# A change to a kernel

A Trainium2 kernel in raw Bass for eight cores. Each change is traced through the code before it is run; then its result is given, and at the end why.

## The inputs

From the reference program:

~~~python
D_MODEL = 1024
BATCH = 1
SEQ = 1024
DEPTH = 1
CHUNK = 64
Q_BLOCK = 128
EPS = 1e-6
A_HEADS = 8
A_HEAD_DIM = 64
A_Q_LORA = 256
A_KV_LORA = 256
IDX_HEADS = 8
IDX_DIM = 64
IDX_TOPK_MAX = 256
ATTN_SCALE = A_HEAD_DIM ** -0.5
IDX_SCALE = (IDX_HEADS * IDX_DIM) ** -0.5
B_HEADS = 4
B_HEAD_DIM = 128
B_QK = B_HEADS * B_HEAD_DIM
CONV_WIDTH = 4
REL_BUCKETS = 32
REL_MAX_DIST = 128
MEM_LEN = 256
X_HEADS = 4
X_HEAD_DIM = 128
P_HEADS = 8
N_KEYS = 128
N_EXPERTS = N_KEYS * N_KEYS
P_TOPK = 16
P_QDIM = 256
P_TOKEN_BLOCK = 128
COL_WIDTHS = (A_Q_LORA, A_KV_LORA, IDX_DIM, IDX_HEADS, B_QK, B_QK, B_QK, B_QK, B_HEADS, B_HEADS)
IN_COLS = sum(COL_WIDTHS)
MIX_WIDTH = A_HEADS * A_HEAD_DIM + B_HEADS * B_HEAD_DIM
kernel_name = 'hybrid_dsa_gdn_peer_block'
~~~

The reference program's inputs, by name, type and shape, before any split over the cores:

~~~text
x: float32 [1, 1024, 1024]
mem: float32 [1, 256, 1024]
g_mix: float32 [1, 1024]
w_in: float32 [1, 1024, 2640]
g_cq: float32 [1, 256]
g_ckv: float32 [1, 256]
g_kidx: float32 [1, 64]
w_uq: float32 [1, 256, 8, 64]
w_iq: float32 [1, 256, 8, 64]
w_uk: float32 [1, 256, 8, 64]
w_uv: float32 [1, 256, 8, 64]
rel_bias: float32 [32, 8]
conv_w: float32 [1, 4, 1536]
A_log: float32 [1, 4]
dt_bias: float32 [1, 4]
g_onorm: float32 [1, 128]
w_out: float32 [1, 1024, 1024]
g_cross: float32 [1, 1024]
g_mem: float32 [1, 1024]
wq_x: float32 [1, 1024, 4, 128]
wk_x: float32 [1, 1024, 4, 128]
wv_x: float32 [1, 1024, 4, 128]
wo_x: float32 [1, 4, 128, 1024]
g_ffn: float32 [1, 1024]
w_pq: float32 [1, 1024, 8, 256]
sub_keys: float32 [1, 8, 2, 128, 128]
u_emb: float32 [1, 16384, 1024]
v_emb: float32 [1, 16384, 1024]
g_final: float32 [1024]
~~~

## The kernel

This version passes the check below. Parts that the changes do not touch are left out, as marked.

~~~python
from contextlib import ExitStack, contextmanager
import math
import numpy as np
import concourse.bass as bass
from concourse import mybir
P = 128
CORES = 8
D_MODEL, SEQ = 1024, 1024
NT = SEQ // P
OWN = NT - 1
DK = D_MODEL // P
CHUNK = 64
EPS = 1e-6
A_HEADS, A_DIM, A_LORA = 8, 64, 256
IDX_HEADS, IDX_DIM, TOPK = 8, 64, 256
B_HEADS, B_DIM = 4, 128
B_QK = B_HEADS * B_DIM
CONV = 4
MEM, X_HEADS, X_DIM = 256, 4, 128
P_HEADS, N_KEYS, P_TOPK = 8, 128, 16
# ... lines 21 to 23 left out
NREL = 3 * P
COL_IDX = 2 * A_LORA
COL_QKV = COL_IDX + IDX_DIM + IDX_HEADS
COL_Z = COL_QKV + 3 * B_QK
# ... lines 28 to 49 left out
class Part:
    def __init__(self, nc, block):
        self.nc, self.block, self.sems = nc, block, []
    def signals(self, name, names):
        sems = {n: self.nc.alloc_semaphore(f"{name}_{n}") for n in names.split()}
        self.sems += list(sems.values())
        return sems
# ... lines 57 to 66 left out
    def then(self, ins):
        self.n += 1
        ins.then_inc(self.sem, 1)
        self.eng.wait_ge(self.sem, self.base + self.n)
# ... lines 71 to 77 left out
def after(eng, ends):
    for sem, value in ends:
        eng.wait_ge(sem, value)
def keep_busy(pe, bank, ident, n):
    for _ in range(n):
        pe.matmul(bank.rearrange("p (a n) -> p a n", n=P), lhsT=ident, rhs=bcast(ident, 1, 4), start=True, stop=True)
def product(pe, out, lhsT, rhs, chunks):
    for k in range(chunks):
        (lh, ll), (rh, rl) = lhsT(k), rhs(k)
        pe.matmul(out, lhsT=lh, rhs=rh, start=(k == 0), stop=False)
# ... lines 88 to 94 stand in the diff
    x_tiles = [OWN, *range(OWN)]
    tiles = [("x", t) for t in x_tiles] + [("mem", t) for t in range(MT)]
    N = len(tiles)
    place = {tile: n for n, tile in enumerate(tiles)}
    cols = lambda i: slice(i * W, (i + 1) * W)
    pieces = [("q", 0, w_in[:, :, 0:W]), ("z", 0, w_in[:, :, COL_Z:COL_Z + W]), ("k", 0, by_k("wk_x")[:, :, cols(0)]), ("k", 1, by_k("wk_x")[:, :, cols(1)]),
              ("v", 0, by_k("wv_x")[:, :, cols(0)]), ("z", 1, w_in[:, :, COL_Z + W:COL_Z + 2 * W]), ("v", 1, by_k("wv_x")[:, :, cols(1)])]
    jobs = [("lat", 0), ("lat", 1), ("lat", 2), ("lat", 3), ("piece", 0), ("lat", 4), ("lat", 5), ("piece", 1), ("lat", 6), ("lat", 7), *(("piece", j) for j in range(2, len(pieces)))]
    NJ, SLOTS = len(jobs), 4
    job_of = {job: i for i, job in enumerate(jobs)}
    HALF_K = DK // 2
    with ExitStack() as ctx:
        sb = lambda n, sh, dt=F32: ctx.enter_context(nc.sbuf_tensor(n, sh, dt))
        turned = [sb(f"in_turned{i}", [P, DK, P])[:, :, :] for i in range(NX - 1)] + [scales.rearrange("p (k n) -> p k n", k=DK)]
# ... lines 109 to 115 stand in the diff
        lat_weight, piece_weight = sb("in_lat_weight", [P, DK * N_LAT]), sb("in_weight", [P, DK * W])
        weight = [z[:, 0:DK * W].rearrange("p (k n) -> p k n", k=DK) for z in (piece_weight, lat_weight)]
        lat_weight = lat_weight[:, :].rearrange("p (k n) -> p k n", k=DK)
        low_, high_ = sb("in_low", [P, NW, DK, W], F32R), sb("in_high", [P, NW, DK, W], F32R)
# ... lines 120 to 126 stand in the diff
        half_k = lambda i: slice(i * HALF_K, (i + 1) * HALF_K)
        split_of = lambda n: tuple(half[:, :, toks(tiles[n][1])] for half in ((hT, hL) if tiles[n][0] == "x" else (memH, memL)))
        sum_of = lambda n: (psm[:, 0:1], psb[:, 0:1], psb[:, 512:513])[n % 3]
        is_k = [kind == "piece" and pieces[which][0] == "k" for kind, which in jobs]
        def wait_evac(eng, i):
            if is_k[i]:
                eng.wait_ge(s["k_evac"], sum(is_k[:i + 1]))
            else:
                eng.wait_ge(s["evac"], i + 1 - sum(is_k[:i + 1]))
        @block.sync
        def _(sp):
            def load_turned(n):
                kind, t = tiles[n]
                if n >= NX:
                    sp.wait_ge(s["lowed"], n - NX + 1)
                sp.dma_start(turned[n % NX], a[f"{kind}_turned"][t]).then_inc(s[f"turned_loaded{n % NX}"], 16)
            sp.dma_start(gain[:, :, :], a["g_in"]).then_inc(s["gain_loaded"], 16)
# ... lines 144 to 148 left out
            sp.dma_start(*loads[0]).then_inc(s["ident_loaded"], 16)
            for dst, src in loads[1:]:
                sp.dma_start(dst, src).then_inc(s["rest_loaded"], 16)
            sp.wait_ge(s["rest_loaded"], 16 * (len(loads) - 1))
        @block.gpsimd
        def _(pool):
            def load_piece(j):
                if j >= NW:
                    pool.wait_ge(s["piece_low"], j - NW + 1)
                elif j == 1:
                    pool.wait_ge(s["lat_low"], 2)
                pool.dma_start(weight[j % NW], pieces[j][2]).then_inc(s[f"piece_loaded{j % NW}"], 16)
            def invert(n):
                pool.wait_ge(s["meaned"], n + 1)
                pool.tensor_tensor(rinv[:, n:n + 1], rinv[:, n:n + 1], power[:, :], ALU.pow).then_inc(s["inverted"], 1)
            pool.memset(ones[:, :], 1.0)
            pool.memset(power[:, :], -0.5).then_inc(s["power_ready"], 1)
            pool.wait_ge(s["power_ready"], 1)
            pool.wait_ge(s["lat_high"], 2)
# ... lines 168 to 183 left out
        def _(pe):
            def spread(n, out):
                return pe.matmul(out, lhsT=rinv[:, n:n + 1].to_broadcast([P, P]), rhs=ident, start=True, stop=True)
            def sum_up(n):
                if n == 0:
                    pe.wait_ge(s["power_ready"], 1)
                else:
                    wait(pe, s["meaned"], n - 2)
                pe.wait_ge(s["reduced"], n + 1)
                pe.matmul(sum_of(n), lhsT=sums[:, n % NS], rhs=ones[:, :], start=True, stop=True).then_inc(s["summed"], 1)
            def latents(n, out):
                at = toks(tiles[n][1])
                pe.wait_ge(s["high"], n + 1)
                for k in range(DK):
                    if n == 0 and k % HALF_K == 0:
                        pe.wait_ge(s["lat_high"], k // HALF_K + 1)
                    pe.matmul(out, lhsT=hT[:, k, at], rhs=lat_high[:, k, :], start=(k == 0), stop=False)
                pe.wait_ge(s["lowed"], n + 1)
# ... lines 202 to 204 left out
                for k in range(DK):
                    if n == 0 and k % HALF_K == 0:
                        pe.wait_ge(s["lat_low"], k // HALF_K + 1)
                    last = pe.matmul(out, lhsT=hT[:, k, at], rhs=lat_low[:, k, :], start=False, stop=(k == DK - 1))
                return last
            def piece(j, out):
                kind, high, low = pieces[j][0], high_[:, j % NW], low_[:, j % NW]
# ... lines 212 to 220 left out
                pe.wait_ge(s["piece_high"], j + 1)
                if kind in "kv":
                    pe.wait_ge(s["lowed"], N)
# ... lines 224 to 226 left out
                for m in range(2 if kind in "kv" else 1):
# ... lines 228 to 230 left out
                    if m == 0 and kind == "k":
                        pe.wait_ge(s["piece_low"], j + 1)
                    for k in range(DK):
                        pe.matmul(part, lhsT=lhs_low(m)(k), rhs=rhs_high(m)(k), start=False, stop=False)
                    if m == 0 and kind != "k":
                        pe.wait_ge(s["piece_low"], j + 1)
# ... lines 237 to 239 left out
            for i, (kind, which) in enumerate(jobs):
# ... lines 241 to 243 left out
                if kind == "lat":
                    last = latents(which, slot[:, 0:N_LAT])
                else:
                    last = piece(which, slot)
                last.then_inc(s["mm"], 1)
                if i == job_of["piece", 2]:
                    pe.wait_ge(s["ident_loaded"], 16)
                    pe.wait_ge(s["inverted"], N)
                    for m in range(MT):
                        last = spread(place["mem", m], psm[:, toks(m)])
                    last.then_inc(s["mem_spread"], 1)
# ... lines 255 to 262 stand in the diff
            def squares(n):
                act.wait_ge(s[f"turned_loaded{n % NX}"], 16 * (n // NX + 1))
                if n >= 2:
                    act.wait_ge(s["reduced"], n - 1)
                act.activation(squares_[:, n % 2], turned[n % NX], ACT.Square).then_inc(s["squared"], 1)
            def lat_split(i):
                act.wait_ge(s[f"lat_loaded{i}"], 16)
                act.activation(lat_high[:, half_k(i), :], lat_weight[:, half_k(i), :], ACT.Copy).then_inc(s["lat_high"], 1)
            def piece_high(j):
                act.wait_ge(s[f"piece_loaded{j % NW}"], 16 * (j // NW + 1))
                if j >= NW:
                    act.wait_ge(s["mm"], job_of["piece", j - NW] + 1)
                act.activation(high_[:, j % NW], weight[j % NW], ACT.Copy).then_inc(s["piece_high"], 1)
            def high(n):
                act.wait_ge(s["gained"], n + 1)
                act.activation(split_of(n)[0], turned[n % NX], ACT.Copy).then_inc(s["high"], 1)
            def token_squares(src, scale, to):
                nonlocal squared
                if squared:
                    act.wait_ge(s["tok_squared"], squared)
                act.activation(tok_junk[:, 0:src.shape[1]], src, ACT.Square, scale=scale, accum_out=ssq[:, to:to + 1]).then_inc(s["tok_squared"], 1)
                squared += 1
            def latents_out(n):
                i, t = job_of["lat", n], tiles[n][1]
                act.wait_ge(s["mm"], i + 1)
                act.wait_ge(s["inverted"], n + 1)
                src, scale = psl[:, i % SLOTS, :], rinv[:, n:n + 1]
                token_squares(src[:, 0:A_LORA], scale, t)
                token_squares(src[:, L_IDX:L_W], scale, NT + 1 + t)
                act.activation(lat[:, t, :], src[:, 0:N_LAT], ACT.Copy, scale=scale).then_inc(s["evac"], 1)
            def piece_out(j):
                i, (kind, m, _) = job_of["piece", j], pieces[j]
                act.wait_ge(s["mm"], i + 1)
                src, own = psl[:, i % SLOTS, :], rinv[:, place["x", OWN]:place["x", OWN] + 1]
                if kind == "q":
                    token_squares(src[:, 0:A_LORA], own, NT)
                    act.activation(cq[:, :], src[:, 0:A_LORA], ACT.Copy, scale=own).then_inc(s["evac"], 1)
                elif kind == "z":
                    act.activation(zs[:, m * W:(m + 1) * W], src[:, 0:W], ACT.Silu, scale=own).then_inc(s["evac"], 1)
                else:
                    act.wait_ge(s["inverted"], N)
# ... lines 304 to 306 left out
                    last.then_inc(s["evac"], 1)
# ... lines 308 to 332 left out
            high(7)
            squares(8)
            piece_high(2)
            latents_out(5)
            high(8)
            squares(9)
            high(9)
            piece_high(3)
# ... lines 341 to 343 left out
            act.wait_ge(s["mem_spread"], 1)
            act.activation(mem_scales[:, :], psm[:, 0:MEM], ACT.Copy).then_inc(s["mem_scales"], 1)
            act.wait_ge(s["x_spread"], 1)
            act.activation(scales, psb[:, :], ACT.Copy)
            piece_high(4)
            piece_high(5)
            piece_high(6)
# ... lines 351 to 357 stand in the diff
            def gained(n):
                dve.wait_ge(s["squared"], n + 1)
                of = gain[:, 0 if tiles[n][0] == "x" else 1, :]
                dve.tensor_tensor(turned[n % NX], turned[n % NX], bcast(of, 2, P), ALU.mult).then_inc(s["gained"], 1)
            def reduced(n):
                if n >= NS:
                    dve.wait_ge(s["summed"], n - NS + 1)
                dve.tensor_reduce(sums[:, n % NS], squares_[:, n % 2].rearrange("p k n -> p n k"), AX.X, ALU.add).then_inc(s["reduced"], 1)
            def mean(n):
                dve.wait_ge(s["summed"], n + 1)
                dve.tensor_scalar(rinv[:, n:n + 1], sum_of(n), 1.0 / D_MODEL, EPS, ALU.mult, ALU.add).then_inc(s["meaned"], 1)
            def low(n):
                dve.wait_ge(s["high"], n + 1)
                high, low = split_of(n)
                dve.tensor_tensor(low, turned[n % NX], high.bitcast(F32), ALU.subtract).then_inc(s["lowed"], 1)
            def lat_split(i):
                dve.wait_ge(s["lat_high"], i + 1)
                dve.tensor_tensor(lat_low[:, half_k(i), :], lat_weight[:, half_k(i), :], lat_high[:, half_k(i), :].bitcast(F32), ALU.subtract).then_inc(s["lat_low"], 1)
            def piece_low(j):
                dve.wait_ge(s["piece_high"], j + 1)
                dve.tensor_tensor(low_[:, j % NW], weight[j % NW], high_[:, j % NW].bitcast(F32), ALU.subtract).then_inc(s["piece_low"], 1)
            def keys_out(j):
                i, m = job_of["piece", j], pieces[j][1]
                dve.wait_ge(s["mm"], i + 1)
                dve.wait_ge(s["mem_scales"], 1)
                dve.tensor_tensor(xkT[:, 2 * m:2 * m + 2, :], psl[:, i % SLOTS, :].rearrange("p (i n) -> p i n", i=2), bcast(mem_scales[:, :], 1, 2), ALU.mult).then_inc(s["k_evac"], 1)
            dve.memset(epst[:, :], EPS).then_inc(s["eps_ready"], 1)
            dve.wait_ge(s["gain_loaded"], 16)
# ... lines 386 to 414 left out
            piece_low(1)
            gained(7)
            reduced(7)
            low(7)
            mean(5)
            gained(8)
            reduced(8)
            low(8)
            mean(6)
            piece_low(2)
            gained(9)
            reduced(9)
            low(9)
            mean(7)
            piece_low(3)
            mean(8)
            mean(9)
            keys_out(2)
            piece_low(4)
# ... lines 434 to 440 stand in the diff
SMALLEST_NORMAL = 1.1754943508222875e-38
class Columns:
    def __init__(self, found):
        self.f = lambda c: found[:, c:c + 1]
        self.i = lambda c: found[:, c:c + 1].bitcast(I32)
def count_above(act, s, score, junk, col, n):
    wait(act, s["guessed"], n)
    act.activation(junk, score, ACT.Sign, bias=col.f(GUESS), accum_out=col.f(COUNT)).then_inc(s["counted"], 1)
def keep_bit(dve, order, s, col, bit, n, first=0):
# ... lines 450 to 460 left out
    if bit:
        dve.tensor_scalar(i(GUESS), i(FOUND), 1 << (bit - 1), None, ALU.bitwise_or).then_inc(s["guessed"], 1)
        dve.wait_ge(s["guessed"], n + first)
def select_top(dve, order, score, adm, col, counted, wide, done):
# ... lines 465 to 479 left out
    order.then(dve.tensor_scalar(counted[0], score, f(UPPER), 0.0, ALU.is_ge, ALU.add, accum_out=f(COUNT)))
# ... lines 481 to 484 left out
    order.then(dve.tensor_scalar(counted[1], score, f(LOWER), 0.0, ALU.is_gt, ALU.add, accum_out=f(COUNT)))
# ... lines 486 to 495 left out
    dve.scalar_tensor_tensor(score, wide[0], MASKED, adm, ALU.mult, ALU.min).then_inc(done, 1)
# ... lines 497 to 503 left out
def project_delta(nc, part, a, hT, hL, scales, wc, nat, qn, ident, score, found, before):
# ... lines 505 to 510 left out
    normed = [kind != "v" for kind, _ in chunks]
    normed_to = lambda c: sum(normed[:c + 1])
    plain_to = lambda c: c + 1 - normed_to(c)
    NORMED = sum(normed)
# ... lines 515 to 519 left out
    with ExitStack() as ctx:
        sb = lambda n, sh, dt=F32: ctx.enter_context(nc.sbuf_tensor(n, sh, dt))
# ... lines 522 to 524 left out
        ssq, rinv = (sb(f"pj_{n}", [P, NORMED, NT]) for n in ("ssq", "rinv"))
        cw, power, junk = sb("pj_cw", [P, CH, CONV]), sb("pj_power", [P, NT]), sb("pj_junk", [P, SEQ])
        psn = ctx.enter_context(nc.psum_tensor("pj_psn", [P, 2, 1024], F32))
        pst = ctx.enter_context(nc.psum_tensor("pj_pst", [P, 2, 1024], F32))
# ... lines 529 to 549 left out
        def _(sp):
            after(sp, before)
# ... lines 552 to 556 left out
        def _(pe):
            after(pe, before)
            def to_token_major(c):
                if c >= 2:
                    wait_staged(pe, c - 2)
                for i, part in enumerate(parts_of(c)):
                    pe.wait_ge(s["silu_done"], parts_to(c) + i + 1)
# ... lines 564 to 570 stand in the diff
                    pe.wait_ge(s["conv_done"], parts_to(c - 1))
                for i, part in enumerate(parts_of(c)):
                    cols = slice(SEQ - QT, SEQ) if is_q[c] else part
                    out = psn[:, c % 2, part.start:part.start + cols.stop - cols.start]
                    for k in range(DK):
                        pe.matmul(out, lhsT=wch[:, c % 2, k, :], rhs=hT[:, k, cols], start=(k == 0), stop=False)
                        pe.matmul(out, lhsT=wch[:, c % 2, k, :], rhs=hL[:, k, cols], start=False, stop=False)
                    if i == 0:
                        wait_low(pe, c)
                    for k in range(DK):
                        last = pe.matmul(out, lhsT=wcl[:, c % 2, k, :], rhs=hT[:, k, cols], start=False, stop=(k == DK - 1))
# ... lines 582 to 587 left out
            keep_busy(pe, psn[:, 0, 0:512], ident, 2)
        @block.scalar
        def _(act):
# ... lines 591 to 596 left out
            def token_major_out(c):
                src = pst[:, c % 2, :].rearrange("p (t n) -> p t n", t=NT)
                if normed[c]:
                    wait(act, s["squared"], normed_to(c) - 1)
# ... lines 601 to 608 left out
                if normed[c]:
                    last.then_inc(s["squared"], 1)
            def last_tap(c, i):
# ... lines 612 to 616 left out
                act.activation(conv[:, c % 2, part], psn[:, c % 2, src], ACT.Copy, scale=cw[:, place[c], CONV - 1:CONV]).then_inc(s["tap_done"], 1)
# ... lines 618 to 645 left out
        def _(pool):
# ... lines 647 to 649 left out
            def invert(c):
                if normed[c]:
                    r, n = normed_to(c) - 1, tiles_of(c)
                    pool.wait_ge(s["squared"], r + 1)
                    order.then(pool.tensor_scalar(rinv[:, r, 0:n], ssq[:, r, 0:n], 1.0, EPS, ALU.mult, ALU.add))
                    pool.tensor_tensor(rinv[:, r, 0:n], rinv[:, r, 0:n], power[:, 0:n], ALU.pow).then_inc(s["inverted"], 1)
# ... lines 656 to 662 left out
        def _(dve):
# ... lines 664 to 667 left out
            def stage_out(c):
# ... lines 669 to 672 left out
                dve.wait_ge(s["inverted"], r + 1)
                if is_q[c]:
                    dve.tensor_scalar(qn[:, chunks[c][1], :], src[:, 0], rinv[:, r, 0:1], B_DIM ** -0.5, ALU.mult, ALU.mult).then_inc(s["key_staged"], 1)
                else:
                    dve.tensor_tensor(nat[:, :, chunks[c][1], :], src, bcast(rinv[:, r, :], 2, P), ALU.mult).then_inc(s["key_staged"], 1)
            def scale(c, i):
# ... lines 679 to 681 left out
                dve.tensor_tensor(out, out, scales[:, tokens], ALU.mult).then_inc(s["scaled"], 1)
# ... lines 683 to 686 left out
            for c in range(CH):
                for i, part in enumerate(parts_of(c)):
# ... lines 689 to 695 left out
                    for tap in reversed(range(CONV - 1)):
# ... lines 697 to 699 left out
                        else:
                            first = max(part.start, back)
# ... lines 702 to 717 left out
def shape_constants():
# ... lines 719 to 722 left out
    tri = np.stack([same & j_le_i, same, even, ~even], 1)
    row, col = i[:, None] % CHUNK, np.arange(CHUNK)[None, :]
    first_level = (row // SQUARE == col // SQUARE) & (row // SUB % 2 == 1) & (col // SUB % 2 == 0)
    rel = np.arange(NREL) - (NEAR - 1)
# ... lines 727 to 731 left out
    relhot = (b == bucket[None, :]).astype(np.float32) - (b == half - 1).astype(np.float32)
    f = lambda z: np.ascontiguousarray(z).astype(np.float32)
    return {
        "ident": f(np.eye(P)), "flip": f(np.eye(P)[::-1]), "tri": f(tri),
# ... lines 736 to 738 left out
        "submask": f(row // SUB == col // SUB),
        "subeye": f(np.broadcast_to(np.eye(SUB).reshape(1, -1), (P, SUB * SUB))),
        "relhot": f(relhot), "iota": f(np.broadcast_to(i[None, :], (P, P))),
    }
def admissible(core):
    m = np.zeros((P, SEQ), np.float32)
# ... lines 745 to 767 stand in the diff
        banks += [(lambda t, j=j: cq[:, j * P:(j + 1) * P], (0,), j, cqT[:, j, :]) for j in range(2)]
        banks += [(lambda t, j=j: lat[:, t, j * P:(j + 1) * P], range(half * 4, half * 4 + 4), 2 + j, latT[:, j, half * 512:(half + 1) * 512]) for half in range(2) for j in range(2)]
        wcol = lambda n, m: (lambda k: w[n][:, k, m * P:(m + 1) * P])
        jobs = [("w_iq", wcol("w_iq", m), lambda k: cqT[:, k, :], P, qiT[:, m, :], 1.0, 4) for m in range(4)]
        hcol = lambda n, h: (lambda k: w[n][:, k, h * A_DIM:(h + 1) * A_DIM])
        jobs += [("w_uq", wcol("w_uq", m), lambda k: cqT[:, k, :], P, None, A_DIM ** -0.5, 4) for m in range(A_HEADS // 2)]
        index_from = len(jobs)
        jobs += [("w_uk", hcol("w_uk", h), None, 512, keysT[:, h, :], 1.0, 8) for h in range(A_HEADS)]
        nj = len(jobs)
        early_bank = lambda i: 1 + i % (USED - 1)
        PAIRS = IDX_HEADS // 2
        pair_bank = lambda pair: 4 * (pair % 2)
        late_bank = lambda i: (i - index_from) % 3
# ... lines 781 to 791 stand in the diff
            sp.dma_start(a["bias_rows"], rowb[:, :]).then_inc(s["bias_stored"], 16)
            for dst, src in early:
                sp.dma_start(dst, src).then_inc(s["early_loaded"], 16)
            sp.wait_ge(s["evac"], index_from)
            by_pair = qT[:, :, :].rearrange("p (m two) n -> p m two n", two=2)
            for half in range(2):
                here, there = (slice(r * A_DIM, (r + 1) * A_DIM) for r in (half, 1 - half))
                sp.dma_start(by_pair[there, :, half], by_pair[here, :, half]).then_inc(s["queries_copied"], 16)
            sp.wait_ge(s["bias_stored"], 16)
            sp.wait_ge(s["early_loaded"], 16 * len(early))
            sp.wait_ge(s["queries_copied"], 32)
# ... lines 803 to 811 stand in the diff
            def gates():
                act.activation(beta[:, :, :], lat[:, :, L_B:L_B + B], ACT.Sigmoid).then_inc(s["beta_ready"], 1)
                act.wait_ge(s["rows_loaded"], 32)
                act.activation(alog[:, :], alog[:, :], ACT.Exp).then_inc(s["alog_done"], 1)
                act.wait_ge(s["dt_added"], 1)
                act.activation(size[:, :, :], gate[:, :, :], ACT.Abs).then_inc(s["abs_done"], 1)
                act.wait_ge(s["abs_done"], 1)
                act.activation(soft[:, :, :], size[:, :, :], ACT.Exp, scale=-1.0).then_inc(s["negexp_done"], 1)
# ... lines 820 to 830 left out
            for h in range(H):
                act.wait_ge(s["index_mm"], h // 2 + 1)
                if h >= 3:
                    act.wait_ge(s["relu_used"], h - 2)
                at = pair_bank(h // 2) + 2 * (h % 2)
                act.activation(dots_[:, h % 3, :], ps[:, at:at + 2, :].rearrange("p a n -> p (a n)"), ACT.Relu).then_inc(s["relu_done"], 1)
                if h % 2:
                    next(steps, None)
            for i in range(index_from, nj):
                name, lhsT, rhs, width, out, scale, needs = jobs[i]
                act.wait_ge(s["proj_mm"], i + 1)
                act.activation(out, ps[:, late_bank(i), 0:width], ACT.Copy, scale=scale).then_inc(s["evac"], 1)
                n = i - index_from - 1
                if 0 <= n < BITS_FIRST:
                    if n == 0:
                        act.wait_ge(s["relu_used"], H)
# ... lines 847 to 856 stand in the diff
                for b, t in enumerate(tiles):
                    last = pe.transpose(ps[:, i % USED, b * P:(b + 1) * P], src(t), consts["ident"])
                last.then_inc(s["transposed"], 1)
            def job(i):
                name, lhsT, rhs, width, out, scale, needs = jobs[i]
                pe.wait_ge(s[name], 16)
                bank = early_bank(i) if i < index_from else late_bank(i)
                if i < index_from:
                    pe.wait_ge(s["lat_ready"], max(needs, bank + 1))
                if i >= index_from + 3:
                    pe.wait_ge(s["evac"], i - 2)
                elif USED - 1 <= i < index_from:
                    pe.wait_ge(s["evac"], i - USED + 2)
                if name != "w_uk":
                    for k in range(2):
                        last = pe.matmul(ps[:, bank, 0:width], lhsT=lhsT(k), rhs=rhs(k), start=(k == 0), stop=(k == 1))
                else:
                    for k in range(2):
                        for half in range(2):
                            moving = latT[:, k, half * 512:(half + 1) * 512]
                            last = pe.matmul(ps[half * A_DIM:(half + 1) * A_DIM, bank, 0:width], lhsT=lhsT(k), rhs=moving, start=(k == 0), stop=(k == 1))
                last.then_inc(s["proj_mm"], 1)
            for i in range(index_from):
                job(i)
            pe.wait_ge(s["evac"], index_from)
            pe.wait_ge(s["lat_ready"], len(banks))
            pe.wait_ge(s["bias_ready"], 1)
            for pair in range(PAIRS):
                if pair >= 2:
                    pe.wait_ge(s["relu_done"], 2 * (pair - 1))
                for c in range(2):
                    for h in (2 * pair, 2 * pair + 1):
                        last = pe.matmul(ps[:, pair_bank(pair) + 2 * (h % 2) + c, :], lhsT=qiT[rows_of(h), pair, :], rhs=idxT[rows_of(h), c * 512:(c + 1) * 512], start=True, stop=True)
                last.then_inc(s["index_mm"], 1)
            pe.wait_ge(s["relu_done"], 2 * (PAIRS - 1))
            pe.wait_ge(s["tri_loaded"], 16)
            pe.wait_ge(s["gate_ready"], 1)
            for i in range(4):
                last = pe.matmul(ps[:, 3, i * 32:(i + 1) * 32], lhsT=tri[:, i, :], rhs=gate[:, :, :].rearrange("p t h -> p (t h)"), start=True, stop=True)
            last.then_inc(s["sums_mm"], 1)
# ... lines 897 to 913 stand in the diff
            last.then_inc(s["normed"], 1)
# ... lines 915 to 920 stand in the diff
            dve.tensor_tensor(gate[:, :, :], lat[:, :, L_A:L_A + B], row(dtb), ALU.add).then_inc(s["dt_added"], 1)
            def evac(i):
                name, lhsT, rhs, width, out, scale, needs = jobs[i]
                dve.wait_ge(s["proj_mm"], i + 1)
                if name == "w_uq":
                    for half in range(2):
                        r = slice(half * A_DIM, (half + 1) * A_DIM)
                        last = dve.tensor_scalar(qT[r, 2 * (i - 4) + half, :], ps[r, early_bank(i), 0:width], scale, None, ALU.mult)
                    last.then_inc(s["evac"], 1)
                else:
                    dve.tensor_scalar(out, ps[:, early_bank(i), 0:width], scale, None, ALU.mult).then_inc(s["evac"], 1)
# ... lines 932 to 957 left out
            dve.wait_ge(s["adm_loaded"], 16)
            for h in range(H):
                dve.wait_ge(s["relu_done"], h + 1)
                dve.scalar_tensor_tensor(score, dots_[:, h % 3, :], widx[:, h:h + 1], score if h else adm, ALU.mult, ALU.add).then_inc(s["relu_used"], 1)
                dve.wait_ge(s["relu_used"], h + 1)
# ... lines 963 to 966 left out
def mixers(nc, part, a, heads, gatings, nat, qn, zs, score, found, adm, mix, spare, consts, late):
    H, B, W4 = A_HEADS, B_HEADS, B_HEADS * P
    LAG = 0
    keysT, qT, latT, w_uv, v = heads
    beta, g, eg, etail, dch, beg = gatings
    ident, dmask, lev = (consts[n] for n in ("ident", "dmask", "lev"))
    with ExitStack() as ctx:
        sb = lambda n, sh, dt=F32: ctx.enter_context(nc.sbuf_tensor(n, sh, dt))
# ... lines 975 to 1002 left out
        ps = ctx.enter_context(nc.psum_tensor("mx_ps", [P, 8, 512], F32))
# ... lines 1004 to 1027 left out
        def _(sp):
            sp.dma_start(shifted.rearrange("p (h c) -> p h c", h=H), bass.AP(a["bias_rows"].tensor, 0, [[1, P], [NREL, H], [1, NEAR]])).then_inc(s["shifted_loaded"], 16)
# ... lines 1030 to 1041 left out
            sp.wait_ge(s["dots_mm"], H)
# ... lines 1043 to 1045 left out
        def _(pe):
# ... lines 1047 to 1052 left out
            def k_transposed(t):
# ... lines 1054 to 1057 left out
                in_chunks(lambda h, c: row_bank[t % 2][chunk(c), h], lambda h, c: g[chunk(c), t, h:h + 1].to_broadcast([CHUNK, CHUNK]), lambda h, c: ident[chunk(c), chunk(c)]).then_inc(s["row_mm"], 1)
# ... lines 1059 to 1080 left out
            flip(3).then_inc(s["bias_mm"], 1)
            pe.wait_ge(s["intra_ready"], 1)
            in_chunks(lambda h, c: narrow(4 + c)[places(h, c), h // 2], lambda h, c: intra[chunk(c), h, :], lambda h, c: ident[chunk(c), chunk(c)]).then_inc(s["intraT_mm"], 1)
# ... lines 1084 to 1200 left out
                if weighed:
                    if (i - LAG) % 2 == 0:
                        weigh_values((i - LAG) // 2 - 1)
                if merged:
                    chunk_uw(i)
            pe.wait_ge(s["outT_ready"], H // 2)
# ... lines 1207 to 1213 stand in the diff
                act.wait_ge(s["k_mm"], t + 1)
                if t >= 2:
                    act.wait_ge(s["kk_mm"], t - 1)
                act.activation(kT_[:, t % 2], bank[4], ACT.Copy).then_inc(s["kT_ready"], 1)
                act.wait_ge(s["dexp_ready"], t + 1)
                act.activation(decay[:, t % 2], decay[:, t % 2], ACT.Exp).then_inc(s["decay_ready"], 1)
# ... lines 1220 to 1222 left out
            act.wait_ge(s["bias_mm"], 1)
# ... lines 1224 to 1244 left out
            for i in range(STEPS):
# ... lines 1246 to 1253 left out
                if weighed:
                    act.wait_ge(s["max_ready"], n + 1)
                    act.activation(logit[n % 2][:, :], logit[n % 2][:, :], ACT.Exp, bias=nmax[:, n:n + 1], accum_out=rsum[:, n:n + 1]).then_inc(s["exp_done"], 1)
# ... lines 1257 to 1280 left out
        def _(pool):
# ... lines 1282 to 1316 left out
            pool.wait_ge(s["bias_mm"], 1)
# ... lines 1318 to 1345 left out
        def _(dve):
# ... lines 1347 to 1415 left out
            def logits(h):
# ... lines 1417 to 1419 left out
                dve.tensor_tensor(logit[h % 2][:, :], psS, score, ALU.add).then_inc(s["logit_done"], 1)
# ... lines 1421 to 1444 left out
            dve.wait_ge(s["exp_done"], H)
# ... lines 1446 to 1449 left out
            dve.tensor_tensor(mix[:, 0:W4].rearrange("p (h d) -> p h d", h=H), ps[:, 2, :].rearrange("p (h d) -> p h d", h=H), bcast(ainv[:, :], 2, A_DIM), ALU.mult).then_inc(s["mixed"], 1)
# ... lines 1451 to 1455 left out
def cross_attention(nc, part, mix, x, w, ident, first, first_loaded, late, late_loaded, wq, wo, kT, v, gain_cross, gain_ffn, places, outT, squares_out, half_before, before):
    H, SCALE = X_HEADS, X_DIM ** -0.5
    HALF_K = DK // 2
    with ExitStack() as ctx:
        sb = lambda n, sh: ctx.enter_context(nc.sbuf_tensor(f"ca_{n}", sh, F32))
# ... lines 1461 to 1466 left out
        largest, nmax, rsum, rinv = (sb(n, [P, H]) for n in ("largest", "nmax", "rsum", "rinv"))
        ssq, scale, power = sb("ssq", [P, 2]), sb("scale", [P, 1]), sb("power", [P, 1])
        ps = ctx.enter_context(nc.psum_tensor("ca_ps", [P, 8, 512], F32))
# ... lines 1470 to 1560 left out
        def _(dve):
# ... lines 1562 to 1581 left out
            dve.tensor_scalar(nmax[:, :], largest[:, :], scale[:, 0:1], None, ALU.mult).then_inc(s["max_ready"], 1)
            for h in range(H):
                dve.wait_ge(s["exp_done"], h + 1)
                order.then(dve.reciprocal(rinv[:, h:h + 1], rsum[:, h:h + 1]))
                dve.tensor_scalar(prob[:, h, :], prob[:, h, :], rinv[:, h:h + 1], None, ALU.mult).then_inc(s["prob_ready"], 1)
# ... lines 1587 to 1594 left out
def experts(nc, part, a, x, hT, squares, gain_row, w_pq, keys, consts, final_gain, out, stored, late_loaded, late_count, half_before, before):
    H, K, W = P_HEADS, P_TOPK, 8
    NC = K + (W - 1) * W + (K - W)
    LAST, HALF_K = NC - (K - W), DK // 2
    SLOTS, NB, PARTS_AT = H * K, 9, (0, 5)
    NORM_STEPS = 1 + 2 * 3
    FIRST = (0, 1, 3)
    ident, iota = consts["ident"], consts["iota"]
    with ExitStack() as ctx:
        sb = lambda n, sh, dt=F32: ctx.enter_context(nc.sbuf_tensor(n, sh, dt))
        hrow = sb("ex_hrow", [P, D_MODEL])
        qT, sc = sb("ex_qT", [P, 2, 2, P]), sb("ex_sc", [P, 2, 2, N_KEYS])
# ... lines 1607 to 1616 left out
        ssq, rinv, power = sb("ex_ssq", [P, 2]), sb("ex_rinv", [P, 2]), sb("ex_power", [P, 1])
# ... lines 1618 to 1635 left out
        def _(pool):
# ... lines 1637 to 1648 left out
            pool.wait_ge(s["squared"], 2)
# ... lines 1650 to 1681 left out
        def _(act):
            after(act, before)
            def route(h):
# ... lines 1685 to 1687 left out
                act.activation(qT[:, h % 2].rearrange("p i n -> p (i n)"), psq[:, h % 2, 0:2 * P], ACT.Copy).then_inc(s["q_ready"], 1)
# ... lines 1689 to 1694 left out
                act.activation(gate[:, h, :], best[:, :], ACT.Exp, bias=nbest[:, :], scale=rinv_x, accum_out=gsum[:, h:h + 1]).then_inc(s["exp_done"], 1)
            def slot(n):
# ... lines 1697 to 1702 left out
                act.activation(weight[:, at], act_[:, at], ACT.Copy, scale=gate[:, n // K, n % K:n % K + 1]).then_inc(s["weighed"], 1)
# ... lines 1704 to 1708 left out
                act.activation(diag[:, n % 2, :], ident, ACT.Copy, scale=weight[:, at]).then_inc(s["diag_ready"], 1)
            by_heads(route, slot)
            for half in range(2):
                act.wait_ge(s["y_added"], half + 1)
                act.activation(half_of(junk[:, 0, :], half), half_of(x, half), ACT.Square, accum_out=ssq[:, half:half + 1]).then_inc(s["squared"], 1)
            act.wait_ge(s["gained"], 2)
            act.wait_ge(s["norm_step"], NORM_STEPS)
            act.activation(half_of(y, 1), half_of(y, 1), ACT.Copy, scale=rinv_y).then_inc(s["y_ready"], 1)
# ... lines 1717 to 1719 left out
        def _(dve):
# ... lines 1721 to 1790 left out
            for half in range(2):
                dve.wait_ge(s["y_added"], half + 1)
                dve.tensor_tensor(half_of(y, half), half_of(x, half), half_of(final_gain, half), ALU.mult).then_inc(s["gained"], 1)
            dve.wait_ge(s["gained"], 1)
# ... lines 1795 to 1802 left out
CONSTANTS = ("ident", "flip", "relhot", "iota", "dmask", "lev", "submask", "subeye", "block_rows")
GAINS = {"g_cross": DK, "g_ffn": DK, "g_lat": 5}
def hybrid_block(nc, a, out):
    whole = lambda t: t[tuple(slice(None) for _ in t.shape)]
    by_k = lambda n: a[n].rearrange("(k p) c -> p k c", p=P)
    stored, wo_loaded, late_loaded = (nc.alloc_semaphore(n) for n in ("output_stored", "wo_loaded", "late_loaded"))
    with ExitStack() as ctx:
        def sb(stack, name, shape, dt=F32, side="left"):
            return stack.enter_context(nc.sbuf_tensor(name, shape, dt, side=side))
        small = {n: sb(ctx, f"c_{n}", list(a[f"c_{n}"].shape)) for n in CONSTANTS}
        small |= {n: sb(ctx, f"s_{n}", [P, w]) for n, w in GAINS.items()}
        stream, xkT, xv = sb(ctx, "stream", [P, 1, D_MODEL]), sb(ctx, "xkT", [P, X_HEADS, MEM]), sb(ctx, "xv", [P, MEM // P, 512])
        consts = {n: whole(t) for n, t in small.items()}
        ident = consts["ident"]
        with ExitStack() as front:
            zs = sb(front, "zs", [P, B_QK])
            gatings = [sb(front, n, [P, NT, B_HEADS]) for n in ("beta", "g", "eg", "etail")] + [sb(front, "dch", [P, 2, NT, B_HEADS]), sb(front, "beg", [P, NT, B_HEADS])]
            with part(nc) as first, ExitStack() as normed:
                hT, hL = sb(normed, "mixT", [P, DK, SEQ], F32R, "right"), sb(normed, "mixL", [P, DK, SEQ], F32R, "right")
# ... lines 1822 to 1837 stand in the diff
            v = sb(front, "v", [P, NT, 512])
            w_out = nat[:, :, :, :].rearrange("p k h n -> p k (h n)")
            wq, wo = keysT[:, :, :], v[:, :, :].rearrange("p (h t) c -> p h (t c)", h=X_HEADS)
            second = ctx.enter_context(part(nc))
            half_over, over = mixers(nc, second, a, (keysT, qT, latT, w_uv, v), gatings, nat, qn, whole(zs), whole(score), whole(found), whole(adm), mix, whole(wc), consts,
                   ((wq, by_k("wq_x")), [(w_out[:, k, :], by_k("w_out")[:, k, :]) for k in range(DK)]))
            right = lambda n, sh: sb(ctx, n, sh, side="right")
            gain_ffn, gain_final = right("gain_ffn", [P, D_MODEL]), right("gain_final", [P, D_MODEL])
            w_pq, keys = right("w_pq", [P, DK, 2 * P_HEADS * P]), right("sub_keys", [P, 2 * P_HEADS, N_KEYS])
            hT, squares = right("own_hT", [P, DK, P]), right("ffn_squares", [P, 2])
            late = [(whole(gain_ffn), a["g_ffn_row"].partition_broadcast(P)), (whole(gain_final), a["g_final"].partition_broadcast(P)), (whole(keys), a["sub_keys"])]
            late += [(w_pq[:, k, :], by_k("w_pq")[:, k, :]) for k in range(DK)]
            half_over, over = cross_attention(nc, second, whole(mix), stream[:, 0], w_out, ident, (wo, a["wo_x"].rearrange("(h p) c -> p h c", p=P)), wo_loaded, late, late_loaded,
                            wq, wo, xkT, xv, consts["g_cross"], consts["g_ffn"], (wc, latT, w_uv), hT, squares, half_over, over)
        experts(nc, second, a, stream[:, 0], hT, squares, whole(gain_ffn), w_pq, keys, consts, whole(gain_final), out, stored, late_loaded, len(late), half_over, over)
def kernel(**inputs):
    import concourse.bacc as bacc
    from concourse.bass_utils import run_bass_kernel_spmd
    g = {n: np.asarray(v) for n, v in inputs.items()}
# ... lines 1857 to 1859 left out
    shared = {
# ... lines 1861 to 1863 left out
        "g_lat": np.stack([*g["g_cq"][0].reshape(2, P), *g["g_ckv"][0].reshape(2, P), np.tile(g["g_kidx"][0], 2)], 1),
# ... lines 1865 to 1889 left out
~~~

## The check

Each version is built for the chip and then run in the instruction-level simulator with its race detector on. The run must end, and the outputs must be finite and agree with the reference within bounds. A version can fail by a data race, a semaphore race, a deadlock, NaN or inf, wrong values, a read of memory that it has not written, or a refusal by the build. The simulator fills memory that was never written with NaN and refuses most reads of bytes that still belong to an earlier tile.

## Change 1, to the kernel above

~~~diff
--- before.py
+++ after.py
@@ -88,7 +88,7 @@
         pe.matmul(out, lhsT=lh, rhs=rl, start=False, stop=False)
         last = pe.matmul(out, lhsT=ll, rhs=rh, start=False, stop=(k == chunks - 1))
     return last
-def inputs(nc, part, a, hT, hL, lat, cq, ssq, zs, xkT, xv, ident, scales, loads):
+def inputs(nc, part, a, hT, hL, lat, cq, ssq, roots, zs, xkT, xv, ident, scales, loads):
     w_in = a["w_in"].rearrange("(k p) c -> p k c", p=P)
     by_k = lambda n: a[n].rearrange("(k p) c -> p k c", p=P)
     MT, NX, NW, NS, W = MEM // P, 3, 2, 4, 256
@@ -109,7 +109,7 @@
         squares_, sums = sb("in_squares", [P, 2, DK, P]), sb("in_sums", [P, NS, P])
         tok_junk, gain = sb("in_tok_junk", [P, A_LORA]), sb("in_gain", [P, 2, DK])
         rinv, power, ones = sb("in_rinv", [P, N]), sb("in_power", [P, 1]), sb("in_ones", [P, 1])
-        root, epst = sb("in_root", [P, 1]), sb("in_eps", [P, 1])
+        epst = sb("in_eps", [P, 1])
         mem_scales = sb("in_mem_scales", [P, MEM])
         memH, memL = sb("in_memH", [P, DK, MEM], F32R), sb("in_memL", [P, DK, MEM], F32R)
         lat_low, lat_high = sb("in_lat_low", [P, DK, N_LAT], F32R), sb("in_lat_high", [P, DK, N_LAT], F32R)
@@ -120,7 +120,7 @@
         psl = ctx.enter_context(nc.psum_tensor("in_psl", [P, SLOTS, 512], F32))
         psb = ctx.enter_context(nc.psum_tensor("in_psb", [P, SEQ], F32))
         psm = ctx.enter_context(nc.psum_tensor("in_psm", [P, 512], F32))
-        s = part.signals("inputs", "gain_loaded ident_loaded rest_loaded eps_ready power_ready squared reduced summed meaned inverted x_spread mem_spread mem_scales gained high lowed tok_squared mm evac k_evac lat_loaded0 lat_loaded1 lat_high lat_low piece_high piece_low "
+        s = part.signals("inputs", "gain_loaded ident_loaded rest_loaded eps_ready power_ready squared reduced summed meaned inverted x_spread mem_spread mem_scales gained high lowed tok_squared mm evac k_evac rooted lat_loaded0 lat_loaded1 lat_high lat_low piece_high piece_low "
             + " ".join(f"turned_loaded{i}" for i in range(NX)) + " " + " ".join(f"piece_loaded{i}" for i in range(NW)))
         block = part.block
         toks = lambda t: slice(t * P, (t + 1) * P)
@@ -255,8 +255,6 @@
                     for t in range(NT):
                         last = spread(place["x", t], psb[:, toks(t)])
                     last.then_inc(s["x_spread"], 1)
-            pe.wait_ge(s["mem_scales"], 1)
-            keep_busy(pe, psm[:, :], ident, 2)
         @block.scalar
         def _(act):
             squared = 0
@@ -351,7 +349,9 @@
             piece_out(4)
             piece_out(5)
             act.wait_ge(s["eps_ready"], 1)
-            act.activation(root[:, :], epst[:, :], ACT.Sqrt)
+            act.wait_ge(s["tok_squared"], squared)
+            act.activation(roots[:, 0:NT + 1], ssq[:, 0:NT + 1], ACT.Sqrt, bias=epst[:, 0:1], scale=1.0 / A_LORA)
+            act.activation(roots[:, NT + 1:], ssq[:, NT + 1:], ACT.Sqrt, bias=epst[:, 0:1], scale=1.0 / IDX_DIM).then_inc(s["rooted"], 1)
             piece_out(6)
         @block.vector
         def _(dve):
@@ -434,7 +434,10 @@
             keys_out(3)
             piece_low(5)
             piece_low(6)
-        return [(s["mm"], NJ), (s["evac"], NJ - sum(is_k)), (s["piece_low"], len(pieces)), (s["inverted"], N), (s["ident_loaded"], 16), (s["rest_loaded"], 16 * (len(loads) - 1))]
+        products, loaded = [(s["mm"], job_of["lat", NT - 1] + 1)], [(s["ident_loaded"], 16), (s["rest_loaded"], 16 * (len(loads) - 1))]
+        latents_over, most_over = [*products, (s["rooted"], 1)], [(s["evac"], NJ - sum(is_k) - 1), *loaded]
+        over = [(s["mm"], NJ), (s["evac"], NJ - sum(is_k)), (s["piece_low"], len(pieces)), (s["inverted"], N), *loaded]
+        return products, latents_over, most_over, over
 GUESS, COUNT, SIDE, BOUND, FOUND, KEEP, SIGN, NEXT, LOW, HIGH, UPPER, LOWER, NEED = range(13)
 FOUND_COLS = 16
 AT_LEAST = 2 * TOPK - SEQ - 0.5
@@ -564,7 +567,6 @@
                     for at in range(part.start, part.stop, P):
                         last = pe.transpose(pst[:, c % 2, at:at + P], conv[:, c % 2, at:at + P], ident)
                     last.then_inc(s["nat_done"], 1)
-            keep_busy(pe, pst[:, 0, 0:512], ident, 2)
             for c in range(CH):
                 pe.wait_ge(s["wc_high"], c + 1)
                 if c >= 2:
@@ -745,23 +747,23 @@
     m[:, :(CORES - 1 - core) * P] = INADMISSIBLE
     m[:CHUNK, SEQ - CHUNK:] = INADMISSIBLE
     return m
-def prepare(nc, part, a, lat, cq, ssq, relb, gains, consts, tri, adm, keysT, qT, latT, score, found, gatings, early, before):
+def prepare(nc, part, a, lat, cq, roots, relb, gains, consts, tri, adm, keysT, qT, latT, score, found, gatings, early, before):
     beta, g, eg, etail, dch, beg = gatings
+    products_before, latents_before, most_before, before = before
     H, B, col = IDX_HEADS, B_HEADS, Columns(found)
     with ExitStack() as ctx:
         sb = lambda n, sh, dt=F32: ctx.enter_context(nc.sbuf_tensor(n, sh, dt))
+        keys, rinv, widx = sb("sp_keys", [P, NT, 2, IDX_DIM]), sb("sp_rinv", [P, 2 * NT + 1]), sb("sp_widx", [P, H])
         w = {n: sb(f"sp_{n}", [P, 2, 512]) for n in ("w_iq", "w_uq", "w_uk")}
         cqT = sb("sp_cqT", [P, 2, P])
-        keys, idxT, qiT = sb("sp_keys", [P, NT, 2, IDX_DIM]), sb("sp_idxT", [P, SEQ]), sb("sp_qiT", [P, 4, P])
+        idxT, qiT = sb("sp_idxT", [P, SEQ]), sb("sp_qiT", [P, 4, P])
         dots_ = sb("sp_dots", [P, 3, SEQ])
-        root, rinv, epst = (sb(f"sp_{n}", [P, 2 * NT + 1]) for n in ("root", "rinv", "eps"))
         rowb = sb("sp_rowb", [A_HEADS, NREL])
-        widx = sb("sp_widx", [P, H])
         dtb, alog = sb("sp_dtb", [P, B]), sb("sp_alog", [P, B])
         size, soft, gate, sums = sb("sp_size", [P, NT, B]), sb("sp_soft", [P, NT, B]), sb("sp_gate", [P, NT, B]), sb("sp_sums", [P, 4, NT, B])
         ps = ctx.enter_context(nc.psum_tensor("sp_ps", [P, 8, 512], F32))
         USED = 7
-        s = part.signals("prepare", "queries_copied w_iq w_uq w_uk early_loaded tri_loaded adm_loaded bias_mm bias_ready bias_stored eps_ready rooted vorder normed transposed lat_ready proj_mm evac index_mm relu_done relu_used "
+        s = part.signals("prepare", "queries_copied w_iq w_uq w_uk early_loaded tri_loaded adm_loaded bias_mm bias_ready bias_stored vorder normed transposed lat_ready proj_mm evac index_mm relu_done relu_used "
             "guessed counted rows_loaded dt_added abs_done negexp_done plus_one_done log_done alog_done soft_ready gate_ready sums_mm sums_ready tail_ready exps_done beta_ready")
         block = part.block
         banks = [(lambda t: keys[:, t].rearrange("p a d -> p (a d)"), range(half * 4, half * 4 + 4), 4, idxT[:, half * 512:(half + 1) * 512]) for half in range(2)]
@@ -781,11 +783,14 @@
         rows_of = lambda h: slice(h % 2 * IDX_DIM, (h % 2 + 1) * IDX_DIM)
         @block.sync
         def _(sp):
+            load = lambda n: sp.dma_start(w[n][:, :, :], a[n].rearrange("(k p) c -> p k c", p=P)).then_inc(s[n], 16)
+            after(sp, products_before)
+            load("w_iq")
             after(sp, before)
+            load("w_uq")
+            load("w_uk")
             sp.dma_start(dtb[:, :], a["dt_bias"].partition_broadcast(P)).then_inc(s["rows_loaded"], 16)
             sp.dma_start(alog[:, :], a["A_log"].partition_broadcast(P)).then_inc(s["rows_loaded"], 16)
-            for n in ("w_iq", "w_uq", "w_uk"):
-                sp.dma_start(w[n][:, :, :], a[n].rearrange("(k p) c -> p k c", p=P)).then_inc(s[n], 16)
             sp.dma_start(adm, a["adm"]).then_inc(s["adm_loaded"], 16)
             sp.dma_start(tri[:, :, :], a["c_tri"]).then_inc(s["tri_loaded"], 16)
             sp.wait_ge(s["bias_ready"], 1)
@@ -803,9 +808,6 @@
         @block.scalar
         def _(act):
             after(act, before)
-            act.wait_ge(s["eps_ready"], 1)
-            act.activation(root[:, 0:NT + 1], ssq[:, 0:NT + 1], ACT.Sqrt, bias=epst[:, 0:1], scale=1.0 / A_LORA)
-            act.activation(root[:, NT + 1:], ssq[:, NT + 1:], ACT.Sqrt, bias=epst[:, 0:1], scale=1.0 / IDX_DIM).then_inc(s["rooted"], 1)
             for i, (src, tiles, gain, out) in enumerate(banks):
                 act.wait_ge(s["transposed"], i + 1)
                 act.activation(out, ps[:, i % USED, 0:len(tiles) * P], ACT.Copy, scale=gains[:, gain:gain + 1]).then_inc(s["lat_ready"], 1)
@@ -847,10 +849,11 @@
                     count_above(act, s, score, dots_[:, 0, :], col, n + 1)
         @block.tensor
         def _(pe):
-            after(pe, before)
-            pe.matmul(ps[0:A_HEADS, USED, 0:NREL], lhsT=relb[:, :], rhs=consts["relhot"], start=True, stop=True).then_inc(s["bias_mm"], 1)
-            keep_busy(pe, ps[:, USED - 1, :], consts["ident"], 2)
+            after(pe, most_before)
             for i, (src, tiles, gain, out) in enumerate(banks):
+                if i == 2:
+                    pe.matmul(ps[0:A_HEADS, USED, 0:NREL], lhsT=relb[:, :], rhs=consts["relhot"], start=True, stop=True).then_inc(s["bias_mm"], 1)
+                    after(pe, before)
                 pe.wait_ge(s["normed"], max(1, i // 2))
                 if i >= USED:
                     pe.wait_ge(s["lat_ready"], i - USED + 1)
@@ -897,17 +900,15 @@
             for i in range(index_from, nj):
                 job(i)
             pe.wait_ge(s["relu_done"], H)
-            keep_busy(pe, ps[:, 5, :], consts["ident"], 4)
+            keep_busy(pe, ps[:, 5, :], consts["ident"], 2)
         @block.vector
         def _(dve):
-            after(dve, before)
             order = Order(dve, s["vorder"])
             row = lambda r: bcast(r[:, :], 1, NT)
-            dve.memset(epst[:, :], EPS).then_inc(s["eps_ready"], 1)
+            after(dve, latents_before)
             dve.memset(col.f(GUESS), 0.0).then_inc(s["guessed"], 1)
             dve.tensor_scalar(widx[:, :], lat[:, OWN, L_W:L_A], (IDX_HEADS * IDX_DIM) ** -0.5, None, ALU.mult)
-            dve.wait_ge(s["rooted"], 1)
-            order.then(dve.reciprocal(rinv[:, :], root[:, :]))
+            order.then(dve.reciprocal(rinv[:, :], roots[:, :]))
             dve.tensor_scalar(cq[:, :], cq[:, :], rinv[:, NT:NT + 1], None, ALU.mult)
             for twice in range(2):
                 last = dve.tensor_tensor(keys[:, :, twice, :], lat[:, :, L_IDX:L_W], bcast(rinv[:, NT + 1:], 2, IDX_DIM), ALU.mult)
@@ -915,6 +916,7 @@
             for half in range(2):
                 ts = slice(half * 4, half * 4 + 4)
                 dve.tensor_tensor(lat[:, ts, 0:A_LORA], lat[:, ts, 0:A_LORA], bcast(rinv[:, ts], 2, A_LORA), ALU.mult).then_inc(s["normed"], 1)
+            after(dve, before)
             dve.wait_ge(s["bias_mm"], 1)
             dve.tensor_copy(rowb[:, :], ps[0:A_HEADS, USED, 0:NREL]).then_inc(s["bias_ready"], 1)
             dve.wait_ge(s["rows_loaded"], 32)
@@ -1207,7 +1209,7 @@
             for pair in range(H // 2):
                 last = pe.transpose(bank[2][:, pair], outT[:, pair, :], ident)
             last.then_inc(s["out_turned"], 1)
-            keep_busy(pe, ps[:, 5, :], ident, 3)
+            keep_busy(pe, ps[:, 5, :], ident, 1)
         @block.scalar
         def _(act):
             for t in range(NT):
@@ -1822,16 +1824,17 @@
                 scales = sb(normed, "scales", [P, SEQ], side="right")
                 with ExitStack() as latents:
                     lat, cq, ssq = sb(latents, "lat", [P, NT, N_LAT], side="right"), sb(latents, "cq", [P, A_LORA], side="right"), sb(latents, "lat_ssq", [P, 2 * NT + 1], side="right")
+                    roots = sb(latents, "lat_roots", [P, 2 * NT + 1], side="right")
                     relb = sb(latents, "rel_bias_sb", [REL_BUCKETS, A_HEADS], side="right")
                     loads = [(whole(t), a[f"c_{n}" if n in CONSTANTS else n]) for n, t in small.items()] + [(stream[:, 0, :], a["x"][OWN * P:, :]), (relb[:, :], a["rel_bias"])]
-                    over = inputs(nc, first, a, hT, hL, lat, cq, ssq, whole(zs), xkT, xv, ident, whole(scales), loads)
+                    over = inputs(nc, first, a, hT, hL, lat, cq, ssq, whole(roots), whole(zs), xkT, xv, ident, whole(scales), loads)
                     score, found = sb(front, "score", [P, SEQ]), sb(front, "found", [P, FOUND_COLS])
                     adm = mix = sb(front, "mix", [P, D_MODEL])
                     keysT, qT = sb(front, "keysT", [P, A_HEADS, SEQ // 2]), sb(front, "qT", [P, A_HEADS, P])
                     wc = sb(front, "wc", [P, 2, DK, P])
                     latT, w_uv = sb(front, "latT", [P, 2, SEQ]), sb(front, "w_uv", [P, 2, 512])
                     with nc.sbuf_tensor("c_tri", [P, 4, P], F32) as tri:
-                        over = prepare(nc, first, a, lat, cq, ssq, relb, consts["g_lat"], consts, tri, whole(adm), keysT, qT, latT, whole(score), whole(found), gatings,
+                        over = prepare(nc, first, a, lat, cq, whole(roots), relb, consts["g_lat"], consts, tri, whole(adm), keysT, qT, latT, whole(score), whole(found), gatings,
                                 [(wc[:, c], by_k("w_in")[:, :, delta_columns(c)]) for c in range(2)] + [(whole(w_uv), by_k("w_uv"))], over)
                 nat, qn = sb(front, "nat", [P, NT, 2 * B_HEADS, P]), sb(front, "qn", [P, B_HEADS, P])
                 project_delta(nc, first, a, hT, hL, whole(scales), wc, nat, qn, ident, whole(score), whole(found), over)
~~~

### Trace

1. Hunks in order.
   - `inputs` takes `roots`. The `in_root` column goes, `in_eps` stays, and semaphore `rooted` is added.
   - PE loses the `mem_scales` wait and a `keep_busy` on `psm`.
   - ACT now takes both square roots of `ssq` into `roots` before `piece_out(6)`.
   - The return value becomes four lists: `products`, `latents_over`, `most_over`, `over`.
   - `project_delta` loses a `keep_busy` on `pst`.
   - `prepare` unpacks the four lists. `sp_keys`, `sp_rinv` and `sp_widx` move ahead of `w`, and its `root`/`eps` go.
   - SP loads `w_iq` after `products` only.
   - ACT loses its roots.
   - PE starts after `most_before`, doing banks 0 and 1 and the `relb` product before `before`.
   - DVE starts after `latents_before`, with `after(dve, before)` later.
   - Two `keep_busy` counts shrink. `lat_roots` (68 bytes) is added on the right side.

2. Values of the new waits. `jobs` is lat0-3 (0-3), piece0 (4), lat4-5 (5, 6), piece1 (7), lat6-7 (8, 9), piece2-6 (10-14), so NJ is 15. `products` is `mm >= 10`. With two "k" pieces, `evac` totals 13 and `most_over` waits for 12. The increments exist, so none of these waits is unreachable.

3. PE's early start. `inputs` declares `psl` (4 banks), `psb` (2) and `psm` (1); `sp_ps` covers all eight. If both take banks from the bottom, `ps` banks 0-3 are the `psl` slots. Is a slot still being read? At `evac >= 12` only `piece_out(6)` is open on ACT, at job 14, slot 14 % 4 = 2. Early transposes go to banks 0 and 1, whose last users are jobs 12 and 13, evacuated. `keys_out` reads slots 2 and 3. The `relb` product uses bank 7, which `inputs` does not use. `ident` and `relb` are covered by `*loaded`. At i = 2, `after(pe, before)` precedes bank 2. No collision here.

4. ACT's roots. `ssq` is read after `act.wait_ge(s["tok_squared"], squared)`, and `epst` after `eps_ready`. `roots` covers 0..8 and 9..16, all 17 columns of `reciprocal(rinv, roots)`. `rooted` rides on the second activation. The Trainium skill says the ScalarE queue is strict FIFO, and the earlier `lat` and `cq` copies stand before it on that queue. The lines with `latents_out(6)` and `(7)` are left out, but `squared` counts their squares. DVE's reads of `lat`, `cq` and `roots` follow `rooted`.

5. Removed waits. PE's `mem_scales` wait protected only the removed `keep_busy` on `psm`. ACT's read of `psm` stands before its last `evac`, and `before` includes `evac` 13, so bank 6 is safe later.

6. SBUF reuse is the main question: the tensors of `prepare` are written before `inputs` has ended. Both scopes allocate from the left side at the same base, after `zs` and `gatings`. Bytes per partition for `inputs`, at no padding:
   - `turned0`, `turned1`: 0-8192
   - `squares_`: to 16384
   - `sums`: to 18432
   - `tok_junk`: to 19456
   - `gain`: to 19520
   - `rinv` (40), `power`, `ones`, `epst` (4 each): to 19572
   - `mem_scales`: to 20596
   - `memH`, `memL`: to 36980
   - then `lat_low` and `lat_high`, each 8 * N_LAT * 4.

   N_LAT's line is left out. The slices give 256 for the latent, 64 for `L_IDX:L_W`, 8 for `L_W:L_A` (the width of `widx`) and 4 + 4 for the gates, which is 336. So `lat_low` ends at 47732, `lat_high` at 58484, and `in_lat_weight` runs 58484-69236.

7. The later scope on the same bytes, at no padding:
   - `score`: 0-4096
   - `found`: to 4160
   - `mix`: to 8256
   - `keysT`: to 24640
   - `qT`: to 28736
   - `wc`: to 36928
   - `latT`: to 45120
   - `w_uv`: to 49216
   - `c_tri`: to 51264
   - `sp_keys`: to 55360
   - `sp_rinv`: to 55428
   - `sp_widx`: to 55460
   - `sp_w_iq`: 55460-59556.

8. DVE's early writes. `found` GUESS at 4096 falls on `turned1`, whose last tile is n = 7. ACT's `high` and DVE's `low` for it preceded lat7's product, since PE waits for `high` and `lowed` at 8, and `mm >= 10` follows. `sp_keys`, `sp_rinv` and `sp_widx` lie in `lat_high`, read last by PE's lat7 and by DVE's own `lat_split`. Closed by `mm >= 10`.

9. `w_iq` on SP. Its span 55460-59556 covers the tail of `lat_high` (dead at `mm >= 10`) and then 58484-59556, the first 1072 bytes of `in_lat_weight`. Is that buffer dead as well? No: `weight = [z[:, 0:DK * W]... for z in (piece_weight, lat_weight)]` makes `weight[1]` the first 8192 bytes of `lat_weight`, 58484-66676. `load_piece(j)` writes `weight[j % NW]`, so pieces 1, 3 and 5 land there.

10. Could padding undo this? With every small tensor rounded up to 32 bytes, `lat_weight` starts at 58592 and `w_iq` ends at 59584, an overlap of 992 bytes. Rounding to 64 gives 58688 and 59648, an overlap of 960. Escaping would need N_LAT of 353 or more at no padding, against 336 from the slices.

11. Order against pieces 3 and 5. `load_piece(3)` waits for `piece_low >= 2`, and `load_piece(5)` for `piece_low >= 4`. ACT's `piece_high(3)` comes after `high(9)`, and DVE's `piece_low(3)` after `low(9)`. SP's gate is `mm >= 10`, which needs lat7's product and so only tile 7's `high` and `lowed`. Nothing orders piece 3's ACT and DVE reads before it. Piece 5 is loaded on the Pool queue once `piece_low` is 4, read by `piece_high(5)` and `piece_low(5)`, with no edge to or from the `w_iq` DMA. SP's earlier wait on `rest_loaded` covers only its own transfers; its lines 144-148 are left out, but the visible load gate there is `lowed`, not `piece_high` or `piece_low`.

12. Does issuing from different queues help? The Trainium skill says nothing orders DMAs except a completion semaphore that the issuer waits on. SP's `w_iq` load and Pool's `load_piece(5)` write the same bytes at the start of `in_lat_weight` with no such wait. Channel k = 0 of `weight[1]` (1024 bytes) lies almost wholly inside the overlap.

13. Remaining places. `w_uq`, `w_uk`, `adm`, `tri` and `early` all stand behind `after(sp, before)`. DVE's copy of `rowb` follows `after(dve, before)`. The lower `keep_busy` counts change only filler products.

14. Forecast: the unordered pair in steps 9-12 exists on every schedule, since no edge joins the two DMAs, and a race detector would meet it before any wrong value is compared. The remaining uncertainty is the unseen N_LAT line and the allocator's exact placement. The rest of the early starts is closed by the waits found. A data race in SBUF is the expected first failure.

Verdict before the run: it fails with a data race (chance of passing: 14 in 100).

### Result

The version failed with a data race.

~~~text
RaceCondition: Single-core race (core 0)
WRITE(sp_w_iq) without proper synchronization with prior op WRITE(in_lat_weight) that updates inputs_piece_loaded1 to 32, but this WRITE only waited on inputs_piece_loaded1 >= 16. Both are SDMA packets (numbered per (queue, engine) ring, over the whole run, in the order their producers registered them): prior is packets on SWDGE queue 0 (qPoolDynamic) engines 0,1,2,3,4,5,6,7,8,9,10,11,12,13,14,15 (#3 on engine 0); current is packets on HWDGE queue of SP (qSPDynamicHW) engines 0,1,2,3,4,5,6,7,8,9,10,11,12,13,14,15 (#27 on engine 0): different DMA queues, and nothing but a waited semaphore order [cut]
Prior Instruction I-111 :  PL DMACopy wait:S[inputs_piece_low]>=2 out=[dt.float32@in_lat_weight_set:[[2688, 128], [256, 8], [1, 256]]] in=[dt.float32@in_wk_x_set+256:[[512, 128], [65536, 8], [1, 256]]] queue=qPoolDynamic mode=Copy oob_is_err=True cce_op=AluOpType.bypass single_packet=False ant_dge_precooked=False  update:S[inputs_piece_loaded1]+=16
Current Instruction I-932 :  SP DMACopy wait:S[inputs_mm]>=10 out=[dt.float32@sp_w_iq_set:[[1024, 128], [512, 2], [1, 512]]] in=[dt.float32@in_w_iq_set:[[512, 128], [65536, 2], [1, 512]]] queue=qSPDynamicHW mode=Copy oob_is_err=True cce_op=AluOpType.bypass single_packet=False ant_dge_precooked=True  update:S[prepare_w_iq]+=16
~~~

## Trying a fix

Steps 9 to 11 found this fault. The current write is `sp_w_iq` behind `inputs_mm` >= 10; the prior is `load_piece(3)`, `inputs_piece_low` >= 2, raising `inputs_piece_loaded1` to 32. Stride 2688 confirms N_LAT 336. `c_tri`, 2048 bytes beneath the early tensors, pushes `w_iq` about 1,000 bytes past `lat_high`.

~~~diff
--- before.py
+++ after.py
@@ -1834,5 +1834,5 @@
                     wc = sb(front, "wc", [P, 2, DK, P])
                     latT, w_uv = sb(front, "latT", [P, 2, SEQ]), sb(front, "w_uv", [P, 2, 512])
-                    with nc.sbuf_tensor("c_tri", [P, 4, P], F32) as tri:
+                    with nc.sbuf_tensor("c_tri", [P, 4, P], F32, side="right") as tri:
                         over = prepare(nc, first, a, lat, cq, whole(roots), relb, consts["g_lat"], consts, tri, whole(adm), keysT, qT, latT, whole(score), whole(found), gatings,
                                 [(wc[:, c], by_k("w_in")[:, :, delta_columns(c)]) for c in range(2)] + [(whole(w_uv), by_k("w_uv"))], over)
~~~

With `c_tri` on the right, `sp_keys` starts at 49216 and `w_iq` lies wholly inside `lat_high`, about 1,000 bytes below `in_lat_weight`. PE's lat7 product, counted by `mm >= 10`, is its last reader. The sum of both sides is unchanged, and `tri` is loaded only after `before`. The risk is a second race among the early starts, or one where left-out tensors of `project_delta` meet the new place of `c_tri`. Chance of passing: 80 in 100.

The patched version passed the check.

The run confirms that moving `c_tri` to the right side removes the reported race and that the early starts bring no second one; the patched version was not run on a chip. The patch cures the fault by placement and adds no wait. It gives up no early start, but safety now rests on a margin of about 1,000 bytes. Allocating `c_tri` on the left after `sp_w_iq` is another place to mend.

## Why change 1 failed

The deciding rule, stated by the Trainium skill's page on DMA and by the message, is that different DMA queues are ordered only by a waited semaphore. SP's early wait covered piece 1 but not the later odd pieces in the aliased buffer.

Before the change `after(sp, before)` stood ahead of all three weight loads, with `piece_low` at 7 and `mm` at 15. A chip would likely be harmed by the failing version: either transfer can overwrite the other's bytes (not run).

The trace in hindsight. The forecast was right. Steps 6, 7, 9 and 11 decided it, by the overlap and the missing order.

Step 11 is false in "needs lat7's product and so only tile 7's `high` and `lowed`": PE runs jobs in order, so `mm >= 10` also covers piece 1 at job 7, with its `piece_high` and `piece_low` waits at 2. That suffices for the message's `>= 16`. The gap for pieces 3 and 5 remains.

Step 12 names `load_piece(5)`; the reported pair has `load_piece(3)`, the same missing edge.

Step 6 inferred N_LAT from slices because its line is left out; 2688 / 8 = 336 settles it. The placement stayed an assumption. The reported conflict fits it, and so does the pass of the patched version, which changes placement alone.

To carry over. When a write into a later scope, by a DMA or an engine, is moved ahead of the full end-of-part waits, list every buffer under its bytes, aliases included, and check that its gate covers the last write and last read of those bytes in each one.
